# A change to a kernel

A Trainium2 kernel in Tile. Each change is traced through the code before it is run; then its result is given, and at the end why.

## The inputs

From the reference program:

~~~python
D_MODEL = 1024
BATCH = 1
SEQ = 256
DEPTH = 2
HEAD_DIM = 64
A_HEADS = 8
IDX_HEADS = 4
IDX_DIM = 64
TOPK_MAX = 256
B_HEADS = 4
B_VDIM = 2 * HEAD_DIM
D_A = A_HEADS * HEAD_DIM
D_B = B_HEADS * B_VDIM
FFN_HIDDEN = -(-8 * D_MODEL // (3 * 256)) * 256
ROPE_THETA = 10000.0
EPS = 1e-6
DENSE_Q_BLOCK = 128
SPARSE_Q_BLOCK = 32
POS_OFFSET_MAX = 4096
IN_WIDTHS = (D_A, D_A, D_A,
             IDX_HEADS * IDX_DIM, IDX_DIM, IDX_HEADS,
             B_HEADS * 2 * HEAD_DIM, B_HEADS * 2 * HEAD_DIM, D_B,
             2 * D_MODEL)
D_IN = sum(IN_WIDTHS)
kernel_name = "hybrid_dsa_diffattn_gated_swiglu"
_drawn_inputs = setup_inputs
def setup_inputs(seed: int = 0) -> dict:
    key = jax.random.key(seed)
    ks = jax.random.split(key, 20)
    f32 = jnp.float32
    def dense(k, shape, fan_in):
        return jax.random.normal(k, shape, f32) * (fan_in ** -0.5)
    def gain(k, shape):
        return 1.0 + 0.02 * jax.random.normal(k, shape, f32)
    x = jax.random.normal(ks[0], (BATCH, SEQ, D_MODEL), f32)
    offset = jax.random.randint(ks[1], (BATCH, 1), 0, POS_OFFSET_MAX, dtype=jnp.int32)
    positions = (offset + jnp.arange(SEQ, dtype=jnp.int32)[None, :]).astype(jnp.int32)
    return {
        "x": x,
        "positions": positions,
        "attn_norm": gain(ks[2], (DEPTH, D_MODEL)),
        "w_in": dense(ks[3], (DEPTH, D_MODEL, D_IN), D_MODEL),
        "gate_bias": 0.1 * jax.random.normal(ks[4], (DEPTH, 2 * D_MODEL), f32),
        "a_q_norm": gain(ks[5], (DEPTH, HEAD_DIM)),
        "a_k_norm": gain(ks[6], (DEPTH, HEAD_DIM)),
        "idx_k_norm": gain(ks[7], (DEPTH, IDX_DIM)),
        "b_q_norm": gain(ks[8], (DEPTH, HEAD_DIM)),
        "b_k_norm": gain(ks[9], (DEPTH, HEAD_DIM)),
        "diff_lambda": 0.1 * jax.random.normal(ks[10], (DEPTH, 4, HEAD_DIM), f32),
        "b_subln": gain(ks[11], (DEPTH, B_VDIM)),
        "w_up_a": dense(ks[12], (DEPTH, D_A, D_MODEL), D_A),
        "w_up_b": dense(ks[13], (DEPTH, D_B, D_MODEL), D_B),
        "w_out": dense(ks[14], (DEPTH, D_MODEL, D_MODEL), D_MODEL),
        "ffn_norm": gain(ks[15], (DEPTH, D_MODEL)),
        "w_ffn_in": dense(ks[16], (DEPTH, D_MODEL, 2 * FFN_HIDDEN), D_MODEL),
        "w_ffn_out": dense(ks[17], (DEPTH, FFN_HIDDEN, D_MODEL), FFN_HIDDEN),
    }
def setup_inputs(seed=0):
    import zlib
    import numpy as np
    out = dict(_drawn_inputs(seed))
    spreads = {}
    factors = {'a_q_norm': 8.0,
     'a_k_norm': 8.0,
     'idx_k_norm': 3.534,
     'b_q_norm': 3.821,
     'b_k_norm': 3.76,
     'b_subln': 3.839}
    for name, (base, spread) in spreads.items():
        noise = np.random.default_rng([zlib.crc32(name.encode()), seed]).standard_normal(out[name].shape)
        drawn = base * np.exp(spread * noise) if base else spread * noise
        out[name] = __import__('jax').numpy.asarray(drawn.astype(out[name].dtype))
    for name, factor in factors.items():
        out[name] = (out[name] * factor).astype(out[name].dtype)
    return out
~~~

## The kernel

This version passes the check below. Parts that the changes do not touch are left out, as marked.

~~~python
import math
from contextlib import ExitStack
import numpy as np
import concourse.bass as bass
import concourse.tile as tile
from concourse import mybir
from concourse._compat import with_exitstack
F32 = mybir.dt.float32
F32R = mybir.dt.float32r
I32 = mybir.dt.int32
AF = mybir.ActivationFunctionType
ALU = mybir.AluOpType
AX = mybir.AxisListType
PSUM = bass.MemoryType.PSUM
P = 128
S = 256
D = 1024
DEPTH = 2
NT = S // P
FF = 2816
NFI = FF // P
NFO = NFI // 2
EARLY = 3
TAIL = 3
EPS = 1e-6
TOPK = S // 4
NEG = -1.0e30
MARK = -3.0e38
CUT = -1.0e37
A_Q, A_K, A_V = 0, 512, 1024
IDX = 1536
IDXW = 256 + 64 + 4
B_Q, B_K, B_V = IDX + IDXW, IDX + IDXW + 512, IDX + IDXW + 1024
GATE = IDX + IDXW + 1536
LAM_INIT = [0.8 - 0.6 * math.exp(-0.3 * l) for l in range(DEPTH)]
KIND = {"aq": 0, "ak": 1, "ik": 2, "bq": 3, "bk": 4}
DIST = 0
RING = 5
RAWS = 5
PARTS = 1
T2K = 17
BEHIND = -150
STEPS = (2, 3, 4, 6, 7, 8)
A_AT, B_AT = (1, 6), (1, 3)
QK_T, IX_T, SC_AT = 4, 4, 1
WARM = 4
MM = 3
def unit_order():
    o = [("ix", 0), ("ix", 1)]
    def blk(n):
        o.extend([(n, 0), (n, 1)])
    blk("ak")
    o.append(("gA", 0))
    blk("aq"), blk("av")
    o.append(("gA", 1))
    blk("bk")
    o.append(("gA", 2))
    blk("bq"), blk("bv")
    o.append(("gA", 3))
    blk("uA")
    o.extend([("gB", i) for i in range(4)])
    blk("uB")
    o.extend([("wo", i) for i in range(4)])
    for i in range(NFI):
        o.append(("fi", i))
        if i % 2 and 0 <= (i - 3) // 2 < NFO - TAIL:
            o.append(("fo", (i - 3) // 2))
    o.extend([("fo", i) for i in range(NFO - TAIL, NFO)])
    return o
ORDER = unit_order()
PACKED = [u for u in ORDER if u[0] != "ix"]
@with_exitstack
def tile_trunk(ctx, tc, x, positions, wpk, widx, gnorm, gcol, gqk, dlam, subln, const, invf, out):
    nc = tc.nc
    cp = ctx.enter_context(tc.tile_pool(name="cp", bufs=1))
    wp = ctx.enter_context(tc.tile_pool(name="wp", bufs=1))
    pp = ctx.enter_context(tc.tile_pool(name="pp", bufs=1))
    tp = ctx.enter_context(tc.tile_pool(name="tp", bufs=2))
    sp = ctx.enter_context(tc.tile_pool(name="sp", bufs=6))
    ps = ctx.enter_context(tc.tile_pool(name="ps", bufs=4, space=PSUM))
    def small(w, name, tag=None, bufs=6):
        return sp.tile([P, w], F32, name=name, tag=tag or f"s{w}", bufs=bufs)
    def t2k(shape, name, dt=F32):
        return tp.tile(shape, dt, name=name, tag="t2k", bufs=T2K)
    def b8(shape, name, dt=F32):
        return pp.tile(shape, dt, name=name, tag="b8", bufs=5)
    def bank(name):
        return ps.tile([P, 512], F32, name=name, tag="ps", bufs=8)
# ... lines 89 to 99 left out
    def split_half(prio=0):
        i, j = divmod(split[0], 2)
        split[0] += 1
        src, w = seq[i]
        c = slice(j * (w // 2), (j + 1) * (w // 2))
        with tc.high_priority(offset=prio):
            if j == 0:
                ready.append([wp.tile([P, 2048], F32R, name=f"w{h}{i}", tag="w" + h, bufs=RING) for h in "hl"])
            hi, lo = ready[i]
            raw = wp.tile([P, 1024], F32, name=f"raw{i}{j}", tag="raw", bufs=RAWS)[:, :w // 2]
# ... lines 110 to 116 left out
    def ensure(k):
        while split[0] < 2 * min(k + 1, len(seq)):
            split_half(BEHIND)
    def unit(l, name, i, kc, w):
        u = uidx[(l, name, i)]
        ensure(u + DIST)
        return [a[:, :kc * w].rearrange("p (a b) -> p a b", a=kc) for a in ready[u]]
    clock = {"q": 0, "n": 0}
    pend = []
    def later(d, fn):
        clock["n"] += 1
        pend.append((clock["q"] + d, clock["n"], fn))
    def tick():
        clock["q"] += 1
        while True:
            due = sorted([p for p in pend if p[0] <= clock["q"]], key=lambda p: p[:2])
            if not due:
                return
            pend.remove(due[0])
            due[0][2]()
    def thread(steps, start):
        for i, s in steps:
            later(start + i, s)
    def drain():
        while pend:
            tick()
    def mm3(acc, stat, mov, first, last):
        (sh, sl), (mh, ml) = stat, mov
        nc.tensor.matmul(acc, lhsT=sh, rhs=mh, start=first, stop=False)
        nc.tensor.matmul(acc, lhsT=sh, rhs=ml, start=False, stop=False)
        nc.tensor.matmul(acc, lhsT=sl, rhs=mh, start=False, stop=last)
    def tok(xT, kc, t):
        return [a[:, kc, t * P:(t + 1) * P] for a in xT]
    def transposes(b, src, chunks):
        for j, c in enumerate(chunks):
            nc.tensor.transpose(b[:, j * P:(j + 1) * P], src[:, c * P:(c + 1) * P], ident)
    xs = [cp.tile([P, D], F32, name=f"x{t}") for t in range(NT)]
    for c in range(2):
        nc.sync.dma_start(xs[0][:, 512 * c:512 * c + 512], x[0, :P, 512 * c:512 * c + 512])
    cst = cp.tile([P, 3 * P], F32, name="cst")
    ident, cb = cst[:, :P], cst[:, P:3 * P]
    mhalf = cp.tile([P, 8], F32, name="mhalf")
    nc.gpsimd.memset(mhalf, -0.5)
    def gain_row(row, name):
        g = [t2k([P, 512], f"{name}{c}") for c in range(2)]
        for c in range(2):
            nc.sync.dma_start(g[c], gnorm[row:row + 1, 512 * c:512 * c + 512].to_broadcast([P, 512]))
        return g
    junk = cp.tile([P, 512], F32, name="junk")
    def rsqrt(dst, src, n):
        w = dst.shape[-1]
        nc.gpsimd.tensor_scalar(dst, src, 1.0 / n, EPS, ALU.mult, ALU.add)
        nc.gpsimd.tensor_tensor(dst, dst, mhalf[:, :w], ALU.pow)
    def hilo(dh, dl_, src):
        nc.scalar.activation(dh, src, AF.Copy)
        nc.vector.tensor_tensor(dl_, src, dh.bitcast(F32), ALU.subtract)
    def heads(v, n):
        return v.rearrange("p (h d) -> p h d", h=n)
    def halves(v):
        return v.rearrange("p h (two d) -> p h two d", two=2)
    def new_norm(name, g):
        return {"h": {}, "g": g, "name": name, "ss": {},
                "T": (b8([P, 8, S], name + "Th", F32R), b8([P, 8, S], name + "Tl", F32R))}
    def norm_half(N, t, c):
        if t not in N["ss"]:
            N["ss"][t] = small(2, f"{N['name']}ss{t}")
        cs = slice(512 * c, 512 * c + 512)
        nc.scalar.activation(junk, xs[t][:, cs], AF.Square, accum_out=N["ss"][t][:, c:c + 1])
    def norm_sum(N, t):
        N["r", t] = r = small(1, f"{N['name']}r{t}")
        ss = N["ss"][t]
        nc.gpsimd.tensor_tensor(r, ss[:, 0:1], ss[:, 1:2], ALU.add)
        rsqrt(r, r, D)
    def norm_scale(N, t):
        r = N["r", t]
        for c in range(2):
            cs = slice(512 * c, 512 * c + 512)
            N["h"][t, c] = t2k([P, 512], f"{N['name']}h{t}{c}")
            nc.vector.scalar_tensor_tensor(N["h"][t, c], xs[t][:, cs], r, N["g"][c], ALU.mult, ALU.mult)
    def norm_T(N, t):
        for g in range(2):
            b = bank(f"{N['name']}T{t}{g}")
            transposes(b, N["h"][t, g], range(4))
            hilo(*[a[:, 4 * g:4 * g + 4, t * P:(t + 1) * P] for a in N["T"]], heads(b, 4))
    gbc = cp.tile([P, DEPTH, 16], F32, name="gbc")
    def consts_in(l):
        gq = t2k([P, 512], f"gq{l}")[:, :320].rearrange("p (a b) -> p a b", a=5)
        nc.sync.dma_start(gq, gqk[l:l + 1, :].to_broadcast([P, 320]).rearrange("p (a b) -> p a b", a=5))
        sb = cp.tile([P, 1], F32, name=f"sb{l}")
        nc.sync.dma_start(sb, subln[l:l + 1, :].rearrange("o p -> p o"))
        dl = t2k([P, 512], f"dl{l}")
        nc.sync.dma_start(dl[:, :256], dlam[l:l + 1, :].to_broadcast([P, 256]))
        if l == 0:
            nc.sync.dma_start(gbc, gcol)
        return gq, dl, sb
    with tc.manual_schedule(engines={mybir.EngineType.DVE, mybir.EngineType.Activation}):
        idle = t2k([P, 512], "idle")
        nc.vector.memset(idle, 0.0)
        warm = bank("warm")
        for _ in range(WARM):
            nc.tensor.matmul(warm, lhsT=idle[:, :P], rhs=idle, start=True, stop=True)
        posi = cp.tile([P, NT], I32, name="posi")
        nc.scalar.dma_start(posi, positions.rearrange("o (t p) -> p (o t)", p=P))
        ivf = cp.tile([P, 32], F32, name="ivf")
# ... lines 221 to 223 left out
        NA = new_norm("a0", gain_row(0, "ga0"))
# ... lines 225 to 230 left out
        MAGIC = 12582912.0
        posf = cp.tile([P, NT], F32, name="posf")
# ... lines 233 to 239 left out
        av = ang.rearrange("p (t two d) -> p two t d", t=NT, two=2)
# ... lines 241 to 250 left out
        pl = cp.tile([P, NT, 2, 64], F32, name="plain")
# ... lines 252 to 268 left out
    def layer_consts(l, gq, dl, sb):
        nc.gpsimd.tensor_scalar(sb, sb, 1.0 - LAM_INIT[l], None, ALU.mult)
        tabs = []
        for t in range(NT):
            cg = pp.tile([P, 5, 64], F32, name=f"cg{l}{t}", tag=f"cg{t}")
            sg = pp.tile([P, 5, 64], F32, name=f"sg{l}{t}", tag=f"sg{t}")
            nc.gpsimd.tensor_tensor(cg, gq, plain[t][:, 0:1, :].to_broadcast([P, 5, 64]), ALU.mult)
            gv = gq.rearrange("p a (two d) -> p a two d", two=2)
            for half in range(2):
                nc.gpsimd.tensor_tensor(
                    sg[:, :, 32 * half:32 * half + 32], gv[:, :, 1 - half, :],
                    plain[t][:, 1:2, 32 * half:32 * half + 32].to_broadcast([P, 5, 32]), ALU.mult)
            tabs.append((cg, sg))
        dv = dl[:, :256].rearrange("p (a two d) -> p a two d", a=2, two=2)
        pr = heads(dl[:, 256:384], 2)
        nc.vector.tensor_tensor(pr, dv[:, :, 0, :], dv[:, :, 1, :], ALU.mult)
        e2 = cp.tile([P, 2], F32, name=f"e2{l}")
        nc.vector.tensor_reduce(e2, pr, AX.X, ALU.add)
        nlam = cp.tile([P, 1], F32, name=f"nlam{l}")
        def lam():
            tc.keep_in_program_order(nc.scalar.activation(e2, e2, AF.Exp))
            nc.vector.tensor_tensor(nlam, e2[:, 1:2], e2[:, 0:1], ALU.subtract)
            nc.vector.tensor_scalar(nlam, nlam, -LAM_INIT[l], None, ALU.add)
        return tabs, sb, nlam, lam
    lays = [layer_consts(0, *C0), None]
    def rope(dst, src, cg, sg, n, name):
        b = t2k([P, 512], name + "b")[:, :n * 64]
        nc.vector.tensor_tensor(dst, src, cg[:, None, :].to_broadcast([P, n, 64]), ALU.mult)
        nc.vector.tensor_tensor(halves(heads(b, n)), halves(src)[:, :, ::-1, :],
                                halves(sg[:, None, :].to_broadcast([P, n, 64])), ALU.mult)
        nc.vector.tensor_tensor(dst, dst, heads(b, n), ALU.add)
    def qk_finish(acc, l, t, kind, dst, rq=None):
        name = f"{kind}{l}{t}"
        cg, sg = lays[l][0][t]
        i = KIND[kind]
        r = small(8, name + "r") if rq is None else rq
        for h in range(8):
            nc.scalar.activation(junk[:, 64 * h:64 * h + 64], acc[:, 64 * h:64 * h + 64], AF.Square,
                                 accum_out=r[:, h:h + 1])
        rsqrt(r, r, 64)
        if rq is None:
            src = t2k([P, 512], name + "xn")
            nc.vector.tensor_tensor(heads(src, 8), heads(acc, 8), r[:, :, None].to_broadcast([P, 8, 64]), ALU.mult)
        else:
            src = acc
            nc.vector.tensor_scalar(r, r, 0.125, None, ALU.mult)
        q = t2k([P, 512], name + "q")
        rope(heads(q, 8), heads(src, 8), cg[:, i, :], sg[:, i, :], 8, name)
        def fin():
            b = bank(name + "T")
            transposes(b, q, range(4))
            nc.scalar.activation(dst(), heads(b, 4), AF.Copy)
        later(QK_T, fin)
    def idx_finish(acc, l, t, I):
        name = f"ix{l}{t}"
        cg, sg = lays[l][0][t]
        iw = I["iw"][t]
        nc.vector.tensor_scalar(iw, acc[:, 320:324], 0.5, None, ALU.mult)
        r = small(1, name + "r")
        nc.scalar.activation(junk[:, :64], acc[:, 256:320], AF.Square, accum_out=r)
        rsqrt(r, r, 64)
        q = t2k([P, 512], name + "q")
        rope(heads(q[:, :256], 4), heads(acc[:, :256], 4), plain[t][:, 0, :], plain[t][:, 1, :], 4, name)
        kn = q[:, 384:448]
        nc.vector.tensor_scalar(kn, acc[:, 256:320], r, None, ALU.mult)
        rope(heads(q[:, 256:320], 1), heads(kn, 1), cg[:, 2, :], sg[:, 2, :], 1, name + "k")
        nc.vector.tensor_copy(q[:, 320:384], q[:, 256:320])
        def fin():
            b = bank(name + "T")
            transposes(b, q, range(3))
            nc.scalar.activation(I["iqT"][t], heads(b[:, :256], 2), AF.Copy)
            nc.scalar.activation(I["ikT"][:, t * P:(t + 1) * P], b[:, 256:384], AF.Copy)
            later(SC_AT, lambda: indexer(l, t, I))
        later(IX_T, fin)
    def indexer(l, t, I):
        K = (t + 1) * P
        o = S - K
        name = f"sc{l}{t}"
        iqT, ikT, iw, nb = I["iqT"][t], I["ikT"], I["iw"][t], I["nb"][t]
# ... lines 348 to 369 left out
    def qk(st, name, qT, kT, c, K):
        st["d"] = [bank(f"{name}l{j}") for j in range(2)]
        for i in range(2):
            for j in range(2):
                nc.tensor.matmul(st["d"][j][:, i * S:i * S + K], lhsT=qT[64 * j:64 * j + 64, c + i, :],
                                 rhs=kT[64 * j:64 * j + 64, c + i, :K], start=True, stop=True)
    def exps(st, name, c, K, bias, s, rq):
        i = c % 2
        m = t2k([P, 512], name + "m")
# ... lines 379 to 384 left out
        for j in range(2):
            nc.scalar.activation(m[:, j * S:j * S + K], m[:, j * S:j * S + K], AF.Exp, bias=mx[:, j:j + 1],
                                 scale=r[:, j:j + 1], accum_out=s[:, j:j + 1])
        return m
    def pair_steps(st, first, exp_fn, T_fn, pv_fn, fin):
        return [
            (0, lambda: (first(), st["qk"](0), exp_fn(0), exp_fn(1))),
            (STEPS[0], lambda: T_fn(0)),
            (STEPS[1], lambda: (T_fn(1), pv_fn(0))),
            (STEPS[2], lambda: (st["qk"](2), exp_fn(2), exp_fn(3), pv_fn(1))),
            (STEPS[3], lambda: T_fn(2)),
            (STEPS[4], lambda: (T_fn(3), pv_fn(2))),
            (STEPS[5], lambda: (pv_fn(3), fin())),
        ]
    def attn_a(l, t, q, kT, v, nb, yT, rq):
        K = (t + 1) * P
        n = t + 1
        st = {"e": {}, "eT": {}}
        def first():
            st["pv"] = bank(f"Apv{l}{t}")
            st["s"] = small(8, f"As{l}{t}", "As", 2)
        st["qk"] = lambda c: qk(st, f"A{l}{t}{c}", q[t], kT, c, K)
        def exp_fn(c):
            st["e"][c] = exps(st, f"A{l}{t}{c}", c, K, nb[:, :K], st["s"][:, 2 * c:2 * c + 2], rq)
        def T_fn(c):
            b = bank(f"A{l}{t}{c}T")
            e = st["e"].pop(c)
            for j in range(2):
                for k in range(n):
                    nc.tensor.transpose(b[:, (n * j + k) * P:(n * j + k + 1) * P],
                                        e[:, j * S + k * P:j * S + k * P + P], ident)
            eT = t2k([P, 512], f"A{l}{t}{c}eT")
            nc.scalar.activation(eT[:, :2 * K], b[:, :2 * K], AF.Copy)
            st["eT"][c] = eT
        def pv_fn(c):
            eT = st["eT"].pop(c)
            for j in range(2):
                h = 2 * c + j
                for k in range(n):
                    nc.tensor.matmul(st["pv"][:, 64 * h:64 * h + 64],
                                     lhsT=eT[:, (n * j + k) * P:(n * j + k + 1) * P],
                                     rhs=v[:, k, 64 * h:64 * h + 64], start=(k == 0), stop=(k == n - 1))
        def fin():
            r = small(8, f"Ar{l}{t}")
            nc.vector.reciprocal(r, st["s"])
            y = t2k([P, 512], f"Ay{l}{t}")
            nc.vector.tensor_tensor(heads(y, 8), heads(st["pv"], 8), r[:, :, None].to_broadcast([P, 8, 64]), ALU.mult)
            def yt():
                b = bank(f"AyT{l}{t}")
                transposes(b, y, range(4))
                hilo(*[a[:, :, t * P:(t + 1) * P] for a in yT], heads(b, 4))
            later(2, yt)
        return pair_steps(st, first, exp_fn, T_fn, pv_fn, fin)
    def attn_b(l, t, q, kT, v, yT, rq):
        K = (t + 1) * P
        n = t + 1
        o = S - K
        st = {"e": {}, "eT": {}}
        _, sb, nlam, _ = lays[l]
        def first():
            st["pv"] = bank(f"Bpv{l}{t}")
            st["s"] = small(8, f"Bs{l}{t}", "As", 2)
            st["r"] = small(8, f"Br{l}{t}", "Br", 2)
        st["qk"] = lambda c: qk(st, f"B{l}{t}{c}", q[t], kT, c, K)
        def exp_fn(h):
            name = f"B{l}{t}{h}"
            s = st["s"][:, 2 * h:2 * h + 2]
            r = st["r"][:, 2 * h:2 * h + 2]
            e = exps(st, name, h, K, cb[:, o:o + K], s, rq)
            nc.vector.reciprocal(r, s)
            cf = small(1, name + "c", "cf")
            nc.vector.scalar_tensor_tensor(cf, r[:, 1:2], nlam, s[:, 0:1], ALU.mult, ALU.mult)
            nc.vector.scalar_tensor_tensor(e[:, :K], e[:, S:S + K], cf, e[:, :K], ALU.mult, ALU.add)
            st["e"][h] = e
        def T_fn(h):
            b = bank(f"B{l}{t}{h}T")
            transposes(b, st["e"].pop(h), range(n))
            eT = t2k([P, 512], f"B{l}{t}{h}eT")
            nc.scalar.activation(eT[:, :K], b[:, :K], AF.Copy)
            st["eT"][h] = eT
        def pv_fn(h):
            eT = st["eT"].pop(h)
            for k in range(n):
                nc.tensor.matmul(st["pv"][:, P * h:P * h + P], lhsT=eT[:, k * P:(k + 1) * P],
                                 rhs=v[:, k, P * h:P * h + P], start=(k == 0), stop=(k == n - 1))
        def fin():
            name = f"Bf{l}{t}"
            ss = small(4, name + "ss")
            for h in range(4):
                nc.scalar.activation(junk[:, P * h:P * h + P], st["pv"][:, P * h:P * h + P], AF.Square,
                                     accum_out=ss[:, h:h + 1])
            r1 = st["r"].rearrange("p (h c) -> p h c", c=2)[:, :, 0]
            w = small(4, name + "w")
            nc.vector.tensor_tensor(w, ss, r1, ALU.mult)
            nc.vector.tensor_tensor(w, w, r1, ALU.mult)
            rsqrt(w, w, P)
            nc.vector.tensor_tensor(w, w, r1, ALU.mult)
            y = t2k([P, 512], name + "y")
            nc.vector.tensor_tensor(heads(y, 4), heads(st["pv"], 4), w[:, :, None].to_broadcast([P, 4, P]), ALU.mult)
            def yt():
                b = bank(name + "T")
                transposes(b, y, range(4))
                yh, yl = [a[:, :, t * P:(t + 1) * P] for a in yT]
                nc.scalar.activation(yh, heads(b, 4), AF.Copy, scale=sb)
                nc.vector.scalar_tensor_tensor(yl, heads(b, 4), sb, yh.bitcast(F32), ALU.mult, ALU.subtract)
            later(3, yt)
        return pair_steps(st, first, exp_fn, T_fn, pv_fn, fin)
    def by_tok(acc, xT, t, W, k0, nk, first, last):
        for kc in range(nk):
            mm3(acc, tok(xT, k0 + kc, t), [a[:, kc, :] for a in W], first and kc == 0, last and kc == nk - 1)
    def by_feat(acc, W, col, xT, nk):
        for kc in range(nk):
            mm3(acc, [a[:, kc, col:col + P] for a in W], [a[:, kc, :] for a in xT], kc == 0, kc == nk - 1)
    def tok_block(l, name, xT, t, evac, ncol=512, mid=None):
        acc = bank(f"{name}{l}{t}")
        for half in range(2):
            by_tok(acc[:, :ncol], xT, t, unit(l, name, half, 4, ncol), 4 * half, 4, half == 0, half == 1)
            if half == 1:
                evac(acc)
            if ncol == 512 or half == 1:
                tick()
            if half == 0 and mid:
                mid()
    def gate_unit(l, g, i, xT, dst):
        W = unit(l, g, i, 8, 256)
        acc = bank(f"{g}{l}{i}")
        for j in range(2):
            by_feat(acc[:, S * j:S * j + S], W, P * j, xT, 8)
            if j == 1:
                for f in range(2):
                    c = 8 * (g == "gB") + 2 * i + f
                    nc.scalar.activation(dst[:, 2 * i + f, :], acc[:, S * f:S * f + S], AF.Identity,
                                         bias=gbc[:, l, c:c + 1])
            tick()
    def up_unit(l, g, i, yT, evac):
        W = unit(l, g, i, 4, 512)
        for h in range(2):
            acc = bank(f"{g}{l}{i}{h}")
            for j in range(2):
                by_feat(acc[:, S * j:S * j + S], W, P * (2 * h + j), yT, 4)
            evac(4 * i + 2 * h, heads(acc, 2))
            tick()
    for l in range(DEPTH):
        xT = NA["T"]
        I = {"iqT": [pp.tile([P, 2, P], F32, name=f"iqT{l}{t}", tag=f"iqT{t}") for t in range(NT)],
             "ikT": pp.tile([P, S], F32, name=f"ikT{l}", tag="ikT"),
             "iw": [cp.tile([P, 4], F32, name=f"iw{l}{t}") for t in range(NT)],
             "nb": [pp.tile([P, S], F32, name=f"nb{l}{t}", tag=f"nb{t}") for t in range(NT)]}
        KV = [b8([P, 2, 1024], f"KV{i}{l}") for i in range(2)]
        K8 = [a[:, 0].rearrange("p (c k) -> p c k", c=4) for a in KV]
        V8 = [a[:, 1].rearrange("p (t d) -> p t d", t=NT) for a in KV]
        Q = {"aq": {}, "bq": {}}
        def q_dst(kind, t):
            def f():
                Q[kind][t] = t2k([P, 4, P], f"{kind}T{l}{t}")
                return Q[kind][t]
            return f
        def k_dst(i, t):
            return lambda: K8[i][:, :, t * P:(t + 1) * P]
        def k_fin(kind, i, t):
            return lambda acc: qk_finish(acc, l, t, kind, k_dst(i, t))
        RQ = {(kind, t): cp.tile([P, 8], F32, name=f"rq{kind}{l}{t}") for kind in ("aq", "bq") for t in range(NT)}
        def q_fin(kind, t):
            return lambda acc: qk_finish(acc, l, t, kind, q_dst(kind, t), RQ[kind, t])
        def v_fin(i, t):
            return lambda acc: nc.scalar.activation(V8[i][:, t, :], acc, AF.Copy)
        for t in range(NT):
            tok_block(l, "ix", xT, t, lambda acc: idx_finish(acc, l, t, I), IDXW)
            tok_block(l, "ak", xT, t, k_fin("ak", 0, t), mid=(lambda: norm_T(NA, 1)) if t == 0 else None)
        gA = b8([P, 8, S], f"gA{l}")
        gate_unit(l, "gA", 0, xT, gA)
        for t in range(NT):
            tok_block(l, "aq", xT, t, q_fin("aq", t))
        yA = [pp.tile([P, 4, S], F32R, name=f"yA{h}{l}", tag="yT", bufs=2) for h in "hl"]
        for t in range(NT):
            tok_block(l, "av", xT, t, v_fin(0, t))
            if t == 0:
                thread(attn_a(l, 0, Q["aq"], K8[0], V8[0], I["nb"][0], yA, RQ["aq", 0]), A_AT[0])
                thread(attn_a(l, 1, Q["aq"], K8[0], V8[0], I["nb"][1], yA, RQ["aq", 1]), A_AT[1])
        gate_unit(l, "gA", 1, xT, gA)
        for t in range(NT):
            tok_block(l, "bk", xT, t, k_fin("bk", 1, t))
        gate_unit(l, "gA", 2, xT, gA)
        for t in range(NT):
            tok_block(l, "bq", xT, t, q_fin("bq", t))
        yB = []
        for t in range(NT):
            tok_block(l, "bv", xT, t, v_fin(1, t))
            if t == 0:
                lays[l][3]()
                thread(attn_b(l, 0, Q["bq"], K8[1], V8[1], yB, RQ["bq", 0]), B_AT[0])
                thread(attn_b(l, 1, Q["bq"], K8[1], V8[1], yB, RQ["bq", 1]), B_AT[1])
        gate_unit(l, "gA", 3, xT, gA)
        nc.scalar.activation(gA, gA, AF.Sigmoid)
        mg = gA
        def up_a(f, acc):
            nc.vector.tensor_tensor(mg[:, f:f + 2, :], acc, gA[:, f:f + 2, :], ALU.mult)
        for i in range(2):
            up_unit(l, "uA", i, yA, up_a)
        yB += [pp.tile([P, 4, S], F32R, name=f"yB{h}{l}", tag="yT", bufs=2) for h in "hl"]
        gB = b8([P, 8, S], f"gB{l}")
        for i in range(4):
            gate_unit(l, "gB", i, xT, gB)
        drain()
        nc.scalar.activation(gB, gB, AF.Sigmoid)
        mT = [b8([P, 8, S], f"mT{h}{l}", F32R) for h in "hl"]
        def up_b(f, acc):
            m = heads(t2k([P, 512], f"m{l}{f}"), 2)
            nc.vector.tensor_tensor(m, acc, gB[:, f:f + 2, :], ALU.mult)
            nc.vector.tensor_tensor(m, m, mg[:, f:f + 2, :], ALU.add)
            hilo(*[a[:, f:f + 2, :] for a in mT], m)
        for i in range(2):
            up_unit(l, "uB", i, yB, up_b)
        NF = new_norm(f"f{l}", gain_row(DEPTH + l, f"gf{l}"))
        wacc = {}
        for n, (c, k, t) in enumerate(((0, 0, 0), (0, 0, 1), (0, 1, 0), (1, 0, 0), (1, 1, 0), (0, 1, 1), (1, 0, 1), (1, 1, 1))):
            if n == 7:
                norm_T(NF, 0)
            if k == 0:
                wacc[c, t] = bank(f"wo{l}{c}{t}")
            by_tok(wacc[c, t], mT, t, unit(l, "wo", 2 * c + k, 4, 512), 4 * k, 4, k == 0, k == 1)
            if k == 1:
# ... lines 607 to 609 left out
                if c == 1:
                    norm_sum(NF, t)
                    norm_scale(NF, t)
            tick()
        fT = NF["T"]
        aT = {}
        if l + 1 < DEPTH:
            lays[l + 1] = layer_consts(l + 1, *consts_in(l + 1))
        for i in range(EARLY):
            aT[i] = t2k([P, 2, S], f"aT{l}{i}", F32R)
        def early_fin(i, t, acc):
            g = t2k([P, 512], f"sg{l}{i}{t}")
            nc.scalar.activation(g[:, :P], acc[:, :P], AF.Silu)
            nc.vector.tensor_tensor(g[:, P:2 * P], g[:, :P], acc[:, P:2 * P], ALU.mult)
            def fin():
                b = bank(f"aTT{l}{i}{t}")
                transposes(b, g, [1])
                hilo(aT[i][:, 0, t * P:(t + 1) * P], aT[i][:, 1, t * P:(t + 1) * P], b[:, :P])
            later(3, fin)
        for t in range(NT):
            for i in range(EARLY):
                if t == 0 and i == EARLY - 1:
                    norm_T(NF, 1)
                acc = bank(f"fe{l}{i}{t}")
                by_tok(acc[:, :256], fT, t, unit(l, "fi", i, 8, 256), 0, 8, True, True)
                early_fin(i, t, acc)
                tick()
        facc = {}
        def fo_part(s, t, c):
            W = unit(l, "fo", s, 2, D)
            if (t, c) not in facc:
                facc[t, c] = bank(f"fo{l}{t}{c}")
            for kc in range(2):
                a = aT[2 * s + kc]
                mm3(facc[t, c], [a[:, j, t * P:(t + 1) * P] for j in range(2)],
                    [w[:, kc, 512 * c:512 * c + 512] for w in W], s == 0 and kc == 0, s == NFO - 1 and kc == 1)
        for i in range(NFI):
            if i >= EARLY:
                W = unit(l, "fi", i, 8, 256)
                acc = bank(f"fi{l}{i}")
                for j in range(2):
                    by_feat(acc[:, S * j:S * j + S], W, P * j, fT, 8)
                    tick()
                g = t2k([P, 512], f"sg{l}{i}")
                nc.scalar.activation(g[:, :S], acc[:, :S], AF.Silu)
                nc.vector.tensor_tensor(g[:, S:], g[:, :S], acc[:, S:], ALU.mult)
                aT[i] = t2k([P, 2, S], f"aT{l}{i}", F32R)
                hilo(aT[i][:, 0, :], aT[i][:, 1, :], g[:, S:])
            s = (i - 3) // 2
            if i % 2 and 0 <= s < NFO - TAIL:
                for t in range(NT):
                    for c in range(2):
                        fo_part(s, t, c)
                    tick()
        if l + 1 < DEPTH:
            NA = new_norm(f"a{l + 1}", gain_row(l + 1, f"ga{l + 1}"))
        for t in range(NT):
            for c in range(2):
                for s in range(NFO - TAIL, NFO):
                    if t == 1 and c == 1 and s == NFO - 2 and l + 1 < DEPTH:
                        norm_T(NA, 0)
# ... lines 671 to 677 left out
                tick()
            if l + 1 < DEPTH:
                norm_sum(NA, t)
                norm_scale(NA, t)
def pack(w_in, w_up_a, w_up_b, w_out, w_ffn_in, w_ffn_out):
    wpk = np.empty((DEPTH, len(PACKED), P, 2048), np.float32)
    widx = np.empty((DEPTH, 2, P, 4 * IDXW), np.float32)
    col = {"ak": A_K, "aq": A_Q, "av": A_V, "bk": B_K, "bq": B_Q, "bv": B_V, "gA": GATE, "gB": GATE + D}
    def lay(w):
        return w.reshape(w.shape[0] // P, P, w.shape[1]).transpose(1, 0, 2).reshape(P, -1)
    for l in range(DEPTH):
        for h in range(2):
            widx[l, h] = lay(w_in[l, 512 * h:512 * h + 512, IDX:IDX + IDXW])
        for n, (name, i) in enumerate(PACKED):
            if name in ("gA", "gB"):
                w = w_in[l, :, col[name] + 256 * i:col[name] + 256 * i + 256]
            elif name in col:
                w = w_in[l, 512 * i:512 * i + 512, col[name]:col[name] + 512]
            elif name in ("uA", "uB"):
                w = (w_up_a if name == "uA" else w_up_b)[l, :, 512 * i:512 * i + 512]
            elif name == "wo":
                c, k = divmod(i, 2)
                w = w_out[l, 512 * k:512 * k + 512, 512 * c:512 * c + 512]
            elif name == "fi":
                w = np.concatenate([w_ffn_in[l, :, P * i:P * i + P], w_ffn_in[l, :, FF + P * i:FF + P * i + P]], axis=1)
            else:
                w = w_ffn_out[l, 256 * i:256 * i + 256, :]
            wpk[l, n] = lay(w)
    return wpk, widx
def kernel(x, positions, attn_norm, w_in, gate_bias, a_q_norm, a_k_norm, idx_k_norm, b_q_norm, b_k_norm,
           diff_lambda, b_subln, w_up_a, w_up_b, w_out, ffn_norm, w_ffn_in, w_ffn_out):
    import concourse.bacc as bacc
    from concourse.bass_utils import run_bass_kernel_spmd
    f = np.asarray
    wpk, widx = pack(f(w_in), f(w_up_a), f(w_up_b), f(w_out), f(w_ffn_in), f(w_ffn_out))
    i = np.arange(P)
    tri = i[None, :] > i[:, None]
    const = np.zeros((P, 3 * P), np.float32)
    const[:, :P] = np.eye(P)
    const[:, 2 * P:3 * P][tri] = NEG
    invf = (np.float32(1) / (10000.0 ** (np.arange(0, 64, 2) / 64)).astype(np.float32)).astype(np.float32)[None]
    arrays = {
        "x": f(x), "positions": f(positions), "wpk": wpk, "widx": widx,
        "gnorm": np.concatenate([f(attn_norm), f(ffn_norm)], axis=0),
        "gcol": f(gate_bias).reshape(DEPTH, 16, P).transpose(2, 0, 1),
        "gqk": np.concatenate([f(a) for a in (a_q_norm, a_k_norm, idx_k_norm, b_q_norm, b_k_norm)], axis=1),
        "dlam": f(diff_lambda).reshape(DEPTH, 256),
        "subln": f(b_subln), "const": const, "invf": invf,
    }
    arrays = {k: np.ascontiguousarray(v) for k, v in arrays.items()}
    nc = bacc.Bacc("TRN2", target_bir_lowering=False, num_devices=1)
    aps = {k: nc.dram_tensor(k, v.shape, mybir.dt.from_np(v.dtype), kind="ExternalInput").ap()
           for k, v in arrays.items()}
    out = nc.dram_tensor("out", (1, S, D), F32, kind="ExternalOutput").ap()
# ... lines 732 to 737 left out
~~~

## The check

Each version is built for the chip and then run in the instruction-level simulator with its race detector on. The run must end, and the outputs must be finite and agree with the reference within bounds. A version can fail by a data race, a semaphore race, a deadlock, NaN or inf, wrong values, a read of memory that it has not written, or a refusal by the build. The simulator fills memory that was never written with NaN and refuses most reads of bytes that still belong to an earlier tile. Tile gives a tile its slot at its first write; tiles of one tag take their slots in the order in which the code first writes them, while other ready work may be reordered; a deadlock over slots is found when the kernel is built. The race detector takes semaphore waits and drains, with what follows from them, as order. Queue order serves between TensorE's matmuls and transposes, except in the row-tile case below; on another engine it does not order a compute instruction's write after an earlier compute instruction's read, whatever the distance. It also counts as data races, when nothing orders them, two engines on one PSUM bank and 32-partition quadrant, reads included; two matmuls from different row tiles of one tiling mode into one bank and quadrant; and two Pool instructions in which different Q7 cores both read or both write the same 16 partitions, the cores being counted from each operand's start partition. A wait on an engine's compute instruction covers its earlier compute instructions. Most reads of SBUF or PSUM bytes last written under another tensor's name are refused, padding included.

## Change 1, to the kernel above

~~~diff
--- before.py
+++ after.py
@@ -18,10 +18,8 @@
 DEPTH = 2
 NT = S // P
 FF = 2816
-NFI = FF // P
-NFO = NFI // 2
-EARLY = 3
-TAIL = 3
+NFO = FF // 256
+TAIL = 2
 EPS = 1e-6
 TOPK = S // 4
 NEG = -1.0e30
@@ -40,37 +38,29 @@
 PARTS = 1
 T2K = 17
 BEHIND = -150
-STEPS = (2, 3, 4, 6, 7, 8)
-A_AT, B_AT = (1, 6), (1, 3)
+STEPS = (3, 4, 6, 8, 9, 11)
+A_AT, B_AT = (1, 7), (1, 3)
 QK_T, IX_T, SC_AT = 4, 4, 1
 WARM = 4
-MM = 3
+MT_AT, FI_AT = 2, 2
+BLOCKS = ("ak", "gA0", "aq", "av", "bk", "gA1", "bq", "bv", "gB0", "uA", "gB1", "uB")
 def unit_order():
     o = [("ix", 0), ("ix", 1)]
     def blk(n):
         o.extend([(n, 0), (n, 1)])
-    blk("ak")
-    o.append(("gA", 0))
-    blk("aq"), blk("av")
-    o.append(("gA", 1))
-    blk("bk")
-    o.append(("gA", 2))
-    blk("bq"), blk("bv")
-    o.append(("gA", 3))
-    blk("uA")
-    o.extend([("gB", i) for i in range(4)])
-    blk("uB")
+    for n in BLOCKS:
+        blk(n)
     o.extend([("wo", i) for i in range(4)])
-    for i in range(NFI):
-        o.append(("fi", i))
-        if i % 2 and 0 <= (i - 3) // 2 < NFO - TAIL:
-            o.append(("fo", (i - 3) // 2))
-    o.extend([("fo", i) for i in range(NFO - TAIL, NFO)])
+    for s in range(NFO):
+        blk(f"fi{s}")
+        if 0 < s <= NFO - TAIL:
+            o.append(("fo", s - 1))
+    o.extend([("fo", s) for s in range(NFO - TAIL, NFO)])
     return o
 ORDER = unit_order()
 PACKED = [u for u in ORDER if u[0] != "ix"]
 @with_exitstack
-def tile_trunk(ctx, tc, x, positions, wpk, widx, gnorm, gcol, gqk, dlam, subln, const, invf, out):
+def tile_trunk(ctx, tc, x, positions, wpk, widx, gnorm, gbias, gqk, dlam, subln, const, invf, out):
     nc = tc.nc
     cp = ctx.enter_context(tc.tile_pool(name="cp", bufs=1))
     wp = ctx.enter_context(tc.tile_pool(name="wp", bufs=1))
@@ -157,11 +147,12 @@
     ident, cb = cst[:, :P], cst[:, P:3 * P]
     mhalf = cp.tile([P, 8], F32, name="mhalf")
     nc.gpsimd.memset(mhalf, -0.5)
-    def gain_row(row, name):
-        g = [t2k([P, 512], f"{name}{c}") for c in range(2)]
-        for c in range(2):
-            nc.sync.dma_start(g[c], gnorm[row:row + 1, 512 * c:512 * c + 512].to_broadcast([P, 512]))
-        return g
+    def row(src, r, c, name):
+        a = t2k([P, 512], name)
+        nc.sync.dma_start(a, src[r:r + 1, 512 * c:512 * c + 512].to_broadcast([P, 512]))
+        return a
+    def gain_row(r, name):
+        return [row(gnorm, r, c, f"{name}{c}") for c in range(2)]
     junk = cp.tile([P, 512], F32, name="junk")
     def rsqrt(dst, src, n):
         w = dst.shape[-1]
@@ -198,7 +189,6 @@
             b = bank(f"{N['name']}T{t}{g}")
             transposes(b, N["h"][t, g], range(4))
             hilo(*[a[:, 4 * g:4 * g + 4, t * P:(t + 1) * P] for a in N["T"]], heads(b, 4))
-    gbc = cp.tile([P, DEPTH, 16], F32, name="gbc")
     def consts_in(l):
         gq = t2k([P, 512], f"gq{l}")[:, :320].rearrange("p (a b) -> p a b", a=5)
         nc.sync.dma_start(gq, gqk[l:l + 1, :].to_broadcast([P, 320]).rearrange("p (a b) -> p a b", a=5))
@@ -206,8 +196,6 @@
         nc.sync.dma_start(sb, subln[l:l + 1, :].rearrange("o p -> p o"))
         dl = t2k([P, 512], f"dl{l}")
         nc.sync.dma_start(dl[:, :256], dlam[l:l + 1, :].to_broadcast([P, 256]))
-        if l == 0:
-            nc.sync.dma_start(gbc, gcol)
         return gq, dl, sb
     with tc.manual_schedule(engines={mybir.EngineType.DVE, mybir.EngineType.Activation}):
         idle = t2k([P, 512], "idle")
@@ -492,9 +480,6 @@
     def by_tok(acc, xT, t, W, k0, nk, first, last):
         for kc in range(nk):
             mm3(acc, tok(xT, k0 + kc, t), [a[:, kc, :] for a in W], first and kc == 0, last and kc == nk - 1)
-    def by_feat(acc, W, col, xT, nk):
-        for kc in range(nk):
-            mm3(acc, [a[:, kc, col:col + P] for a in W], [a[:, kc, :] for a in xT], kc == 0, kc == nk - 1)
     def tok_block(l, name, xT, t, evac, ncol=512, mid=None):
         acc = bank(f"{name}{l}{t}")
         for half in range(2):
@@ -505,24 +490,17 @@
                 tick()
             if half == 0 and mid:
                 mid()
-    def gate_unit(l, g, i, xT, dst):
-        W = unit(l, g, i, 8, 256)
-        acc = bank(f"{g}{l}{i}")
-        for j in range(2):
-            by_feat(acc[:, S * j:S * j + S], W, P * j, xT, 8)
-            if j == 1:
-                for f in range(2):
-                    c = 8 * (g == "gB") + 2 * i + f
-                    nc.scalar.activation(dst[:, 2 * i + f, :], acc[:, S * f:S * f + S], AF.Identity,
-                                         bias=gbc[:, l, c:c + 1])
-            tick()
-    def up_unit(l, g, i, yT, evac):
-        W = unit(l, g, i, 4, 512)
-        for h in range(2):
-            acc = bank(f"{g}{l}{i}{h}")
-            for j in range(2):
-                by_feat(acc[:, S * j:S * j + S], W, P * (2 * h + j), yT, 4)
-            evac(4 * i + 2 * h, heads(acc, 2))
+    def gates(l, g, c, xT, dst):
+        gb = row(gbias, l, 2 * (g == "gB") + c, f"{g}{l}{c}b")
+        for t in range(NT):
+            tok_block(l, f"{g}{c}", xT, t, lambda acc: nc.vector.tensor_tensor(
+                dst[:, t, 512 * c:512 * c + 512], acc, gb, ALU.add))
+    def ups(l, g, c, yT, evac):
+        W = unit(l, g, c, 4, 512)
+        for t in range(NT):
+            acc = bank(f"{g}{l}{c}{t}")
+            by_tok(acc, yT, t, W, 0, 4, True, True)
+            evac(c, t, acc)
             tick()
     for l in range(DEPTH):
         xT = NA["T"]
@@ -548,53 +526,53 @@
             return lambda acc: qk_finish(acc, l, t, kind, q_dst(kind, t), RQ[kind, t])
         def v_fin(i, t):
             return lambda acc: nc.scalar.activation(V8[i][:, t, :], acc, AF.Copy)
-        for t in range(NT):
-            tok_block(l, "ix", xT, t, lambda acc: idx_finish(acc, l, t, I), IDXW)
-            tok_block(l, "ak", xT, t, k_fin("ak", 0, t), mid=(lambda: norm_T(NA, 1)) if t == 0 else None)
-        gA = b8([P, 8, S], f"gA{l}")
-        gate_unit(l, "gA", 0, xT, gA)
-        for t in range(NT):
-            tok_block(l, "aq", xT, t, q_fin("aq", t))
-        yA = [pp.tile([P, 4, S], F32R, name=f"yA{h}{l}", tag="yT", bufs=2) for h in "hl"]
-        for t in range(NT):
-            tok_block(l, "av", xT, t, v_fin(0, t))
-            if t == 0:
-                thread(attn_a(l, 0, Q["aq"], K8[0], V8[0], I["nb"][0], yA, RQ["aq", 0]), A_AT[0])
-                thread(attn_a(l, 1, Q["aq"], K8[0], V8[0], I["nb"][1], yA, RQ["aq", 1]), A_AT[1])
-        gate_unit(l, "gA", 1, xT, gA)
-        for t in range(NT):
-            tok_block(l, "bk", xT, t, k_fin("bk", 1, t))
-        gate_unit(l, "gA", 2, xT, gA)
-        for t in range(NT):
-            tok_block(l, "bq", xT, t, q_fin("bq", t))
-        yB = []
-        for t in range(NT):
-            tok_block(l, "bv", xT, t, v_fin(1, t))
-            if t == 0:
-                lays[l][3]()
-                thread(attn_b(l, 0, Q["bq"], K8[1], V8[1], yB, RQ["bq", 0]), B_AT[0])
-                thread(attn_b(l, 1, Q["bq"], K8[1], V8[1], yB, RQ["bq", 1]), B_AT[1])
-        gate_unit(l, "gA", 3, xT, gA)
-        nc.scalar.activation(gA, gA, AF.Sigmoid)
-        mg = gA
-        def up_a(f, acc):
-            nc.vector.tensor_tensor(mg[:, f:f + 2, :], acc, gA[:, f:f + 2, :], ALU.mult)
-        for i in range(2):
-            up_unit(l, "uA", i, yA, up_a)
-        yB += [pp.tile([P, 4, S], F32R, name=f"yB{h}{l}", tag="yT", bufs=2) for h in "hl"]
-        gB = b8([P, 8, S], f"gB{l}")
-        for i in range(4):
-            gate_unit(l, "gB", i, xT, gB)
-        drain()
-        nc.scalar.activation(gB, gB, AF.Sigmoid)
-        mT = [b8([P, 8, S], f"mT{h}{l}", F32R) for h in "hl"]
-        def up_b(f, acc):
-            m = heads(t2k([P, 512], f"m{l}{f}"), 2)
-            nc.vector.tensor_tensor(m, acc, gB[:, f:f + 2, :], ALU.mult)
-            nc.vector.tensor_tensor(m, m, mg[:, f:f + 2, :], ALU.add)
-            hilo(*[a[:, f:f + 2, :] for a in mT], m)
-        for i in range(2):
-            up_unit(l, "uB", i, yB, up_b)
+        gA, gB, yA, yB, mT = [], [], [], [], []
+        cols = [slice(512 * c, 512 * c + 512) for c in range(2)]
+        def y_tiles(n):
+            return [pp.tile([P, 4, S], F32R, name=f"{n}{h}{l}", tag="yT", bufs=2) for h in "hl"]
+        def up_a(c, t, acc):
+            nc.vector.tensor_tensor(gA[0][:, t, cols[c]], acc, gA[0][:, t, cols[c]], ALU.mult)
+        def up_b(c, t, acc):
+            m = t2k([P, 512], f"m{l}{c}{t}")
+            nc.vector.tensor_tensor(m, acc, gB[0][:, t, cols[c]], ALU.mult)
+            nc.vector.tensor_tensor(m, m, gA[0][:, t, cols[c]], ALU.add)
+            def fin():
+                b = bank(f"mT{l}{c}{t}")
+                transposes(b, m, range(4))
+                hilo(*[a[:, 4 * c:4 * c + 4, t * P:(t + 1) * P] for a in mT], heads(b, 4))
+            later(MT_AT, fin)
+        for name in BLOCKS:
+            if name[0] == "g":
+                G, c = (gA if name[1] == "A" else gB), int(name[2])
+                if c == 0:
+                    G.append(b8([P, NT, D], f"{name}{l}"))
+                gates(l, name[:2], c, xT, G[0])
+                if c == 1:
+                    nc.scalar.activation(G[0], G[0], AF.Sigmoid)
+            elif name == "uA":
+                for c in range(2):
+                    ups(l, "uA", c, yA, up_a)
+                yB += y_tiles("yB")
+            elif name == "uB":
+                mT += [b8([P, 8, S], f"mT{h}{l}", F32R) for h in "hl"]
+                for c in range(2):
+                    ups(l, "uB", c, yB, up_b)
+            else:
+                for t in range(NT):
+                    if name == "ak":
+                        tok_block(l, "ix", xT, t, lambda acc: idx_finish(acc, l, t, I), IDXW)
+                    fin = {"ak": lambda: k_fin("ak", 0, t), "bk": lambda: k_fin("bk", 1, t),
+                           "aq": lambda: q_fin("aq", t), "bq": lambda: q_fin("bq", t),
+                           "av": lambda: v_fin(0, t), "bv": lambda: v_fin(1, t)}[name]()
+                    tok_block(l, name, xT, t, fin, mid=(lambda: norm_T(NA, 1)) if name == "ak" and t == 0 else None)
+                    if name == "av" and t == 0:
+                        yA += y_tiles("yA")
+                        for i in range(NT):
+                            thread(attn_a(l, i, Q["aq"], K8[0], V8[0], I["nb"][i], yA, RQ["aq", i]), A_AT[i])
+                    if name == "bv" and t == 0:
+                        lays[l][3]()
+                        for i in range(NT):
+                            thread(attn_b(l, i, Q["bq"], K8[1], V8[1], yB, RQ["bq", i]), B_AT[i])
         NF = new_norm(f"f{l}", gain_row(DEPTH + l, f"gf{l}"))
         wacc = {}
         for n, (c, k, t) in enumerate(((0, 0, 0), (0, 0, 1), (0, 1, 0), (1, 0, 0), (1, 1, 0), (0, 1, 1), (1, 0, 1), (1, 1, 1))):
@@ -615,51 +593,33 @@
         aT = {}
         if l + 1 < DEPTH:
             lays[l + 1] = layer_consts(l + 1, *consts_in(l + 1))
-        for i in range(EARLY):
-            aT[i] = t2k([P, 2, S], f"aT{l}{i}", F32R)
-        def early_fin(i, t, acc):
-            g = t2k([P, 512], f"sg{l}{i}{t}")
-            nc.scalar.activation(g[:, :P], acc[:, :P], AF.Silu)
-            nc.vector.tensor_tensor(g[:, P:2 * P], g[:, :P], acc[:, P:2 * P], ALU.mult)
+        facc = {}
+        def fi_fin(s, t, acc):
+            g = t2k([P, 512], f"sg{l}{s}{t}")
+            nc.scalar.activation(g[:, :S], acc[:, :S], AF.Silu)
+            nc.vector.tensor_tensor(g[:, S:], g[:, :S], acc[:, S:], ALU.mult)
             def fin():
-                b = bank(f"aTT{l}{i}{t}")
-                transposes(b, g, [1])
-                hilo(aT[i][:, 0, t * P:(t + 1) * P], aT[i][:, 1, t * P:(t + 1) * P], b[:, :P])
-            later(3, fin)
-        for t in range(NT):
-            for i in range(EARLY):
-                if t == 0 and i == EARLY - 1:
-                    norm_T(NF, 1)
-                acc = bank(f"fe{l}{i}{t}")
-                by_tok(acc[:, :256], fT, t, unit(l, "fi", i, 8, 256), 0, 8, True, True)
-                early_fin(i, t, acc)
-                tick()
-        facc = {}
+                b = bank(f"aTT{l}{s}{t}")
+                transposes(b, g, range(2, 4))
+                a = t2k([P, 2, 2, P], f"aT{l}{s}{t}", F32R)
+                hilo(a[:, 0], a[:, 1], heads(b[:, :S], 2))
+                aT[s, t] = a
+            later(FI_AT, fin)
         def fo_part(s, t, c):
             W = unit(l, "fo", s, 2, D)
             if (t, c) not in facc:
                 facc[t, c] = bank(f"fo{l}{t}{c}")
             for kc in range(2):
-                a = aT[2 * s + kc]
-                mm3(facc[t, c], [a[:, j, t * P:(t + 1) * P] for j in range(2)],
+                mm3(facc[t, c], [aT[s, t][:, j, kc] for j in range(2)],
                     [w[:, kc, 512 * c:512 * c + 512] for w in W], s == 0 and kc == 0, s == NFO - 1 and kc == 1)
-        for i in range(NFI):
-            if i >= EARLY:
-                W = unit(l, "fi", i, 8, 256)
-                acc = bank(f"fi{l}{i}")
-                for j in range(2):
-                    by_feat(acc[:, S * j:S * j + S], W, P * j, fT, 8)
-                    tick()
-                g = t2k([P, 512], f"sg{l}{i}")
-                nc.scalar.activation(g[:, :S], acc[:, :S], AF.Silu)
-                nc.vector.tensor_tensor(g[:, S:], g[:, :S], acc[:, S:], ALU.mult)
-                aT[i] = t2k([P, 2, S], f"aT{l}{i}", F32R)
-                hilo(aT[i][:, 0, :], aT[i][:, 1, :], g[:, S:])
-            s = (i - 3) // 2
-            if i % 2 and 0 <= s < NFO - TAIL:
+        for s in range(NFO):
+            for t in range(NT):
+                tok_block(l, f"fi{s}", fT, t, lambda acc: fi_fin(s, t, acc),
+                          mid=(lambda: norm_T(NF, 1)) if s == 0 and t == 0 else None)
+            if 0 < s <= NFO - TAIL:
                 for t in range(NT):
                     for c in range(2):
-                        fo_part(s, t, c)
+                        fo_part(s - 1, t, c)
                     tick()
         if l + 1 < DEPTH:
             NA = new_norm(f"a{l + 1}", gain_row(l + 1, f"ga{l + 1}"))
@@ -682,24 +642,25 @@
 def pack(w_in, w_up_a, w_up_b, w_out, w_ffn_in, w_ffn_out):
     wpk = np.empty((DEPTH, len(PACKED), P, 2048), np.float32)
     widx = np.empty((DEPTH, 2, P, 4 * IDXW), np.float32)
-    col = {"ak": A_K, "aq": A_Q, "av": A_V, "bk": B_K, "bq": B_Q, "bv": B_V, "gA": GATE, "gB": GATE + D}
+    col = {"ak": A_K, "aq": A_Q, "av": A_V, "bk": B_K, "bq": B_Q, "bv": B_V,
+           "gA0": GATE, "gA1": GATE + 512, "gB0": GATE + 1024, "gB1": GATE + 1536}
     def lay(w):
         return w.reshape(w.shape[0] // P, P, w.shape[1]).transpose(1, 0, 2).reshape(P, -1)
     for l in range(DEPTH):
         for h in range(2):
             widx[l, h] = lay(w_in[l, 512 * h:512 * h + 512, IDX:IDX + IDXW])
         for n, (name, i) in enumerate(PACKED):
-            if name in ("gA", "gB"):
-                w = w_in[l, :, col[name] + 256 * i:col[name] + 256 * i + 256]
-            elif name in col:
+            if name in col:
                 w = w_in[l, 512 * i:512 * i + 512, col[name]:col[name] + 512]
             elif name in ("uA", "uB"):
                 w = (w_up_a if name == "uA" else w_up_b)[l, :, 512 * i:512 * i + 512]
             elif name == "wo":
                 c, k = divmod(i, 2)
                 w = w_out[l, 512 * k:512 * k + 512, 512 * c:512 * c + 512]
-            elif name == "fi":
-                w = np.concatenate([w_ffn_in[l, :, P * i:P * i + P], w_ffn_in[l, :, FF + P * i:FF + P * i + P]], axis=1)
+            elif name.startswith("fi"):
+                c = 256 * int(name[2:])
+                w = w_ffn_in[l, 512 * i:512 * i + 512]
+                w = np.concatenate([w[:, c:c + 256], w[:, FF + c:FF + c + 256]], axis=1)
             else:
                 w = w_ffn_out[l, 256 * i:256 * i + 256, :]
             wpk[l, n] = lay(w)
@@ -719,7 +680,7 @@
     arrays = {
         "x": f(x), "positions": f(positions), "wpk": wpk, "widx": widx,
         "gnorm": np.concatenate([f(attn_norm), f(ffn_norm)], axis=0),
-        "gcol": f(gate_bias).reshape(DEPTH, 16, P).transpose(2, 0, 1),
+        "gbias": f(gate_bias),
         "gqk": np.concatenate([f(a) for a in (a_q_norm, a_k_norm, idx_k_norm, b_q_norm, b_k_norm)], axis=1),
         "dlam": f(diff_lambda).reshape(DEPTH, 256),
         "subln": f(b_subln), "const": const, "invf": invf,
~~~

### Trace

**Step 1. The hunks in order.**
- Constants: `NFI`, `EARLY`, `MM` go; `NFO = FF // 256` = 11; `TAIL` 3 to 2; `STEPS` is now (3, 4, 6, 8, 9, 11); `A_AT` is (1, 7), `B_AT` stays (1, 3); `MT_AT`, `FI_AT` = 2; `BLOCKS` is new.
- `unit_order`: every block is two units; each `fi{s}` is two units and `fo` trails by one.
- `row`/`gain_row`: broadcast DMA rows in tag `t2k`; `gbc` is removed.
- `by_feat`, `gate_unit`, `up_unit` become `gates`, `ups` (token-major, one bank per t).
- Layer body: a loop over `BLOCKS`; gA and gB are `[P, NT, D]` in tag `b8`; mT is made by delayed transposes; `drain()` before `uB` is gone.
- FFN: `fi_fin` with delayed transposes into `[P, 2, 2, P]` t2k tiles keyed (s, t).
- `pack` and `arrays`: new layouts and `gbias`.

**Step 2. Weight layouts.** Does each unit fit its use? A gate unit is 512 rows by 512 columns, so `lay` gives 4·512 = 2048 columns; `tok_block` asks `unit(l, name, half, 4, 512)`. `fi{s}` joins 256 gate and 256 up columns, also 4·512, and the last slice is 2560 to 2816, which equals `FF`. `fo` stays 256 rows by 1024. All equal 2048, and `wpk` has that width. The name `f"{g}{c}"` gives `gA0`, present in `col` and `BLOCKS`.

**Step 3. Gate bias.** `row(gbias, l, 2 * (g == "gB") + c, ...)` reads columns up to 3·512+512 = 2048, the width of `gate_bias`. The add takes one PSUM input, `acc`, and one SBUF input, `gb`, and writes SBUF; the PSUM page allows a Vector instruction one PSUM tensor input. The DMA writes all 512 columns of `gb` before the add by dataflow. Legal.

**Step 4. b8 slots, five in all.** Before `gB0` the live tiles are aTh, aTl, KV0, KV1 and gA. Does gB wait on something issued after it? The clock has to be counted from the layer start. `ix` ticks once and every 512-wide `tok_block` twice, so the block ends fall at: ak 6, gA0 10, aq 14, av 18, bk 22, gA1 26, bq 30, bv 34, gB0 38, uA 42, gB1 46, uB 50 (`ups` ticks once per t, four per block). `attn_a` threads are registered after `av` t=0, at 16. For t=1 they start at 23 and end at 23+11 = 34, the last read of KV0. gB's first write is the evac at 35. KV0 is therefore released by instructions issued earlier.

mT's two halves are first written at 48, after the aT reads end with `gB1`, so slots exist for them as well.

**Step 5. yA.** Is it complete before `uA`? t=0: start 17, fin at 28, `later(2, yt)` at 30. t=1: fin at 34, yt at 36. `uA` issues its first matmul at 38. The inputs also hold: `aq` t=0 is evacuated at 11 and transposed at 15, before 17; t=1 is evacuated at 13 and transposed at 17, before 23; the indexer, whose body is partly left out, is called at 5 and 8. yA is written two ticks ahead of its reader.

**Step 6. yB.** The removed `drain()` used to flush every pending closure before the uB units. Do the ticks now suffice? `thread(attn_b(...), B_AT[i])` runs after `bv` t=0, at clock 30+2 = 32, and `later` adds the offset to the clock.

- t=0: start 33; steps at 33, 36, 37, 39, 41, 42, 44. The last is `(pv_fn(3), fin())` at 44. `fin` ends with `later(3, yt)`, so yt is due at 47.
- t=1: start 35; last step 46; yt due at 49.

Ticks from 32 to `uB`: `bv` t=1 gives 2, `gB0` 4, `uA` 4, `gB1` 4, a total of 14, so the clock stands at 46.

`ups(l, "uB", 0, yB, up_b)` then runs its first trip: `by_tok(acc, yT, t, W, 0, 4, True, True)` with t=0 at clock 46, then `evac`, and only then `tick()`, which moves to 47 and runs yt for t=0. The matmuls that read `yB[0][:, kc, 0:128]` and the low part are issued before the only instructions that write them: `nc.scalar.activation(yh, heads(b, 4), AF.Copy, scale=sb)` and the `scalar_tensor_tensor` into `yl`.

Second trip, t=1: read at 47, written at 49, also early. Third trip (c=1, t=0): read at 48, after the write at 47. Fourth (c=1, t=1): read at 49, after yt ran in the tick to 49.

**Step 7. Could anything else write yB first or move the clock?** `yB += y_tiles("yB")` after `uA` only makes the tiles; no memset or copy fills them. `tick()` is called in `tok_block` twice at `ncol == 512`, in `ups` once per t, and `unit`, `ensure` and `row` do not call it in the printed lines. The printed loop has no `drain()` ahead of `uB`. The left-out part of `exps` computes scores and is called from within a tick. A dependency tracker that records accesses in program order can see no earlier writer for the first uB read, so no wait could repair it: the later write would be ordered after that read.

The tag `yT` has two buffers, last holding yA. At the first read neither yB tile has been written, so neither has obtained its slot; whatever bytes might be addressed belong to yA or to nothing.

**Step 8. mT.** Could `wo` outrun its transposes? up_b evacs occur at 46, 47, 48, 49, so fins are due at 48, 49, 50, 51. `wo` n=0 at 50 reads c=0 t=0 (48), n=1 reads c=0 t=1 (49), n=2 reads c=1 t=0 (50), and the first c=1 t=1 read is n=5 at 55. No gap here.

**Step 9. FFN.** Let `fi10` start at x. t=0 evac is at x+1, fin at x+3; t=1 evac at x+3, fin at x+5. `fo_part(s - 1, ...)` for s up to 9 uses tiles a whole block old. The tail reads `aT[10, 0]` from x+4, after x+3; the t=0 trips tick to at least x+6 before `aT[10, 1]` is wanted. The transposes `range(2, 4)` take columns 256 to 511 of `g`, which hold the product. The first half, mid-call `norm_T(NF, 1)`, comes before fT t=1 is read. Every aT tile has its writer first.

**Step 10. Closures and t2k.** `k_fin("ak", 0, t)` and its siblings are called at once, so t is bound; `fi_fin` and `up_b` take their indices as parameters. A total of live t2k tiles cannot be formed with `exps` and the indexer partly left out, so nothing is concluded from it.

**Step 11. Weighing.** One fault is certain on every schedule and occurs in layer 0: the uB matmuls for c=0 read yB for t=0 one tick before its first write, and for t=1 two ticks before. The available margin is 14 ticks against 15 and 17 needed. How the builder treats a read of a tile with no slot is not stated by the Trainium skill; a refusal or a slot deadlock at build is a smaller possibility. The forecast is a read of memory not written under that tile's name.

Verdict before the run: it reads memory that it has not written, or goes out of bounds (chance of passing: 4 in 100).

### Result

The version read memory that it had not written, or went out of bounds.

~~~text
RuntimeError: Attempt to read data for sbuf tensor yBh0_1651 (id: 266) accessed memory that's potentially conflicting with
  - yAh0_752 (line 532, id: 134)
~~~

## Trying a fix

Step 6 already found this: the message's `yBh0_1651` is the high `yB` tile of layer 0, read by `uB` at clock 46, and `yAh0_752` holds the shared `yT` bytes. The repair must run each pending `yt` closure before the first `uB` trip that reads its t; the removed `drain()` does so whatever the offsets.

~~~diff
--- before.py
+++ after.py
@@ -555,4 +555,5 @@
                 yB += y_tiles("yB")
             elif name == "uB":
+                drain()
                 mT += [b8([P, 8, S], f"mT{h}{l}", F32R) for h in "hl"]
                 for c in range(2):
~~~

At clock 46 only the two `yt` closures, due at 47 and 49, are pending. The drain issues both, so every `yB` column has its writer before `uB`. The `mT` closures then fall at 51 to 54, while `wo` starts at 53 and reads them in time. The drain lets the two `y` tiles go before `m` needs slots. A later fault hidden by this one, perhaps in the new FFN, remains the main risk. Chance of passing: 85 in 100.

The patched version passed the check.

The pass confirms that issuing both `yt` closures ahead of `uB` closes the fault and that no second one hid behind it in this check; the patched version was not run on a chip. The patch cures the fault by restoring one line. In the code it also puts `yt` for t=1 ahead of the first `uB` matmuls, which need only t=0. For the order alone it would be enough to issue that closure before the second trip of `uB`; that was not run.

## Why change 1 failed

The rule, from the check's text: most reads of SBUF or PSUM bytes last written under another tensor's name are refused. Before the change, the `drain()` ahead of the sigmoid of `gB` issued every pending closure first, so the delays of branch B did not matter to `uB`.

On a chip the values would be wrong too: the early matmuls are issued ahead of the writers and would use branch A's leftovers. Not run.

The trace in hindsight. Step 6 decided it, and its counts recompute.

Step 11's 14 available ticks hold for t=0; t=1 is read one tick later and has 15, still short of 17.

Step 7's "The left-out part of `exps` computes scores" is a guess on unprinted lines, and the verdict does not need it. Its "belong to yA or to nothing" is settled by the message: yA. Step 11's doubt about a refusal or slot deadlock at build is settled too: the run reached the read and stopped there.

To carry over. When a change removes a `drain()`, alters delays such as `STEPS`, or alters the number of ticks before a reader, recount the tick at which each delayed closure first writes its tile and compare it with the tick at which the first reader is issued, for every t.
